# Hand three of the twelve per-block weight low-part subtractions of the FFN loop from the GpSimd engine to the Vector engine

A Trainium2 kernel in raw Bass, reviewed for correctness before it was run.

## The reference

~~~python
import jax, jax.numpy as jnp
from jax import lax
import numpy as np
D_MODEL = 1024
BATCH = 1
SEQ = 1024
DEPTH = 2
DEC_BATCH = 8
DEC_SEQ = 4
PAST_LEN = 4096
PAGE_SIZE = 128
N_HEADS = 8
NOPE_DIM = 64
ROPE_DIM = 32
V_DIM = 64
Q_LORA = 256
KV_LORA = 128
MLA_WIDTH = N_HEADS * V_DIM
GM_GROUPS = 8
GM_HEAD_DIM = 64
GM_WIDTH = GM_GROUPS * GM_HEAD_DIM
CHUNK = 128
IN_WIDTH = Q_LORA + KV_LORA + ROPE_DIM + 2 * GM_WIDTH
D_FF = 4 * D_MODEL
ROPE_THETA = 10000.0
EPS = 1e-6
Q_BLOCK = 128
ATTN_SCALE = (NOPE_DIM + ROPE_DIM) ** -0.5
NEG_INF = -1e30
kernel_name = "hybrid_mla_chunk_gmlp_decode_step"
def rmsnorm(x, g):
    xf = x.astype(jnp.float32)
    y = xf * lax.rsqrt(jnp.mean(xf * xf, axis=-1, keepdims=True) + EPS)
    return (y * g.astype(jnp.float32)).astype(x.dtype)
def rope(x, pos):
    half = ROPE_DIM // 2
    freqs = ROPE_THETA ** (-jnp.arange(half, dtype=jnp.float32) / half)
    ang = pos.astype(jnp.float32)[:, None] * freqs[None, :]
    cos = jnp.cos(ang)[None, :, None, :]
    sin = jnp.sin(ang)[None, :, None, :]
    x1 = x[..., :half].astype(jnp.float32)
    x2 = x[..., half:].astype(jnp.float32)
    out = jnp.concatenate([x1 * cos - x2 * sin, x2 * cos + x1 * sin], axis=-1)
    return out.astype(x.dtype)
def project(h, pos, w_in, q_norm, w_uq, kv_norm, w_uk, v_norm):
    z = jnp.einsum('btd,de->bte', h, w_in)
    s1 = Q_LORA
    s2 = s1 + KV_LORA
    s3 = s2 + ROPE_DIM
    s4 = s3 + GM_WIDTH
    q_lat, c_kv, k_pe, u, v = jnp.split(z, [s1, s2, s3, s4], axis=-1)
    q = jnp.einsum('btr,rhe->bthe', rmsnorm(q_lat, q_norm), w_uq)
    q_nope, q_pe = q[..., :NOPE_DIM], q[..., NOPE_DIM:]
    q_pe = rope(q_pe, pos)
    q_abs = jnp.einsum('bthn,chn->bthc', q_nope, w_uk)
    c_kv = rmsnorm(c_kv, kv_norm)
    k_pe = rope(k_pe[:, :, None, :], pos)[:, :, 0, :]
    v = rmsnorm(v, v_norm)
    return q_abs, q_pe, c_kv, k_pe, u, v
def latent_attention(q_abs, q_pe, c_kv, k_pe, q_pos, k_pos, w_uv):
    s = (jnp.einsum('bqhc,bkc->bhqk', q_abs, c_kv, preferred_element_type=jnp.float32)
         + jnp.einsum('bqhr,bkr->bhqk', q_pe, k_pe, preferred_element_type=jnp.float32)) * ATTN_SCALE
    mask = k_pos[None, :] <= q_pos[:, None]
    s = jnp.where(mask[None, None], s, NEG_INF)
    p = jax.nn.softmax(s, axis=-1).astype(c_kv.dtype)
    o_lat = jnp.einsum('bhqk,bkc->bqhc', p, c_kv)
    o = jnp.einsum('bqhc,chv->bqhv', o_lat, w_uv)
    return o.reshape(o.shape[0], o.shape[1], MLA_WIDTH)
def prompt_attention(q_abs, q_pe, c_kv, k_pe, w_uv):
    B, T = q_abs.shape[0], q_abs.shape[1]
    nb = T // Q_BLOCK
    qa = q_abs.reshape(B, nb, Q_BLOCK, N_HEADS, KV_LORA).transpose(1, 0, 2, 3, 4)
    qp = q_pe.reshape(B, nb, Q_BLOCK, N_HEADS, ROPE_DIM).transpose(1, 0, 2, 3, 4)
    k_pos = jnp.arange(T, dtype=jnp.int32)
    def one_block(args):
        qa_b, qp_b, i = args
        q_pos = i * Q_BLOCK + jnp.arange(Q_BLOCK, dtype=jnp.int32)
        return latent_attention(qa_b, qp_b, c_kv, k_pe, q_pos, k_pos, w_uv)
    o = lax.map(one_block, (qa, qp, jnp.arange(nb, dtype=jnp.int32)))
    return o.transpose(1, 0, 2, 3).reshape(B, T, MLA_WIDTH)
def chunk_gating(u, v, w_s, b_s):
    B, T = u.shape[0], u.shape[1]
    n_chunks = -(-T // CHUNK)
    pad = n_chunks * CHUNK - T
    vp = jnp.pad(v, ((0, 0), (0, pad), (0, 0))).reshape(B, n_chunks, CHUNK, GM_GROUPS, GM_HEAD_DIM)
    w = w_s * jnp.tril(jnp.ones((CHUNK, CHUNK), dtype=w_s.dtype))
    mixed = jnp.einsum('gij,bnjgd->bnigd', w, vp) + b_s.T[None, None, :, :, None]
    mixed = mixed.reshape(B, n_chunks * CHUNK, GM_WIDTH)[:, :T]
    return u * mixed
def trunk_layer(x, pos, attend, nm_pre, nm_post, w_in, q_norm, w_uq, kv_norm, w_uk, w_uv,
                v_norm, w_s, b_s, w_out, nf_pre, nf_post, w_up, w_down):
    h = rmsnorm(x, nm_pre)
    q_abs, q_pe, c_kv, k_pe, u, v = project(h, pos, w_in, q_norm, w_uq, kv_norm, w_uk, v_norm)
    a_out = attend(q_abs, q_pe, c_kv, k_pe, w_uv)
    g_out = chunk_gating(u, v, w_s, b_s)
    mix = jnp.einsum('bte,ed->btd', jnp.concatenate([a_out, g_out], axis=-1), w_out)
    x = x + rmsnorm(mix, nm_post)
    hf = jnp.einsum('btd,df->btf', rmsnorm(x, nf_pre), w_up)
    f = jnp.einsum('btf,fd->btd', jnp.square(jax.nn.relu(hf)), w_down)
    x = x + rmsnorm(f, nf_post)
    return x, c_kv, k_pe, v
def setup_inputs(seed: int = 0) -> dict:
    key = jax.random.key(seed)
    ks = jax.random.split(key, 24)
    n_pages = PAST_LEN // PAGE_SIZE
    n_phys = (DEC_BATCH * n_pages * 5) // 4
    f32 = jnp.float32
    def nrm(k, shape, scale=1.0):
        return jax.random.normal(k, shape, f32) * scale
    def gain(k, shape):
        return 1.0 + 0.1 * jax.random.normal(k, shape, f32)
    page_table = jax.random.permutation(ks[4], n_phys)[:DEC_BATCH * n_pages]
    page_table = page_table.reshape(DEC_BATCH, n_pages).astype(jnp.int32)
    return {
        "x_prompt": nrm(ks[0], (BATCH, SEQ, D_MODEL)),
        "x_sample": nrm(ks[1], (DEC_BATCH, DEC_SEQ, D_MODEL)),
        "cache_kv_latent": nrm(ks[2], (DEPTH, n_phys, PAGE_SIZE, KV_LORA)),
        "cache_k_rope": nrm(ks[3], (DEPTH, n_phys, PAGE_SIZE, ROPE_DIM)),
        "page_table": page_table,
        "norm_mix_pre": gain(ks[5], (DEPTH, D_MODEL)),
        "norm_mix_post": gain(ks[6], (DEPTH, D_MODEL)),
        "w_in": nrm(ks[7], (DEPTH, D_MODEL, IN_WIDTH), D_MODEL ** -0.5),
        "q_norm": gain(ks[8], (DEPTH, Q_LORA)),
        "w_uq": nrm(ks[9], (DEPTH, Q_LORA, N_HEADS, NOPE_DIM + ROPE_DIM), Q_LORA ** -0.5),
        "kv_norm": gain(ks[10], (DEPTH, KV_LORA)),
        "w_uk": nrm(ks[11], (DEPTH, KV_LORA, N_HEADS, NOPE_DIM), KV_LORA ** -0.5),
        "w_uv": nrm(ks[12], (DEPTH, KV_LORA, N_HEADS, V_DIM), KV_LORA ** -0.5),
        "v_norm": gain(ks[13], (DEPTH, GM_WIDTH)),
        "w_spatial": nrm(ks[14], (DEPTH, GM_GROUPS, CHUNK, CHUNK), CHUNK ** -0.5),
        "b_spatial": gain(ks[15], (DEPTH, GM_GROUPS, CHUNK)),
        "w_out": nrm(ks[16], (DEPTH, MLA_WIDTH + GM_WIDTH, D_MODEL), (MLA_WIDTH + GM_WIDTH) ** -0.5),
        "norm_ffn_pre": gain(ks[17], (DEPTH, D_MODEL)),
        "norm_ffn_post": gain(ks[18], (DEPTH, D_MODEL)),
        "w_ff_up": nrm(ks[19], (DEPTH, D_MODEL, D_FF), D_MODEL ** -0.5),
        "w_ff_down": nrm(ks[20], (DEPTH, D_FF, D_MODEL), D_FF ** -0.5),
    }
def reference(x_prompt, x_sample, cache_kv_latent, cache_k_rope, page_table,
              norm_mix_pre, norm_mix_post, w_in, q_norm, w_uq, kv_norm, w_uk, w_uv,
              v_norm, w_spatial, b_spatial, w_out, norm_ffn_pre, norm_ffn_post,
              w_ff_up, w_ff_down):
    B, T = x_prompt.shape[0], x_prompt.shape[1]
    DB, DT = x_sample.shape[0], x_sample.shape[1]
    past_len = page_table.shape[1] * PAGE_SIZE
    pos_prompt = jnp.arange(T, dtype=jnp.int32)
    pos_sample = past_len + jnp.arange(DT, dtype=jnp.int32)
    xp, xs = x_prompt, x_sample
    ckv_p, kpe_p, ckv_s, kpe_s, v_s = [], [], [], [], []
    for l in range(DEPTH):
        weights = (norm_mix_pre[l], norm_mix_post[l], w_in[l], q_norm[l], w_uq[l], kv_norm[l],
                   w_uk[l], w_uv[l], v_norm[l], w_spatial[l], b_spatial[l], w_out[l],
                   norm_ffn_pre[l], norm_ffn_post[l], w_ff_up[l], w_ff_down[l])
        xp, c_p, k_p, _ = trunk_layer(xp, pos_prompt, prompt_attention, *weights)
        past_c = cache_kv_latent[l][page_table].reshape(DB, past_len, KV_LORA)
        past_k = cache_k_rope[l][page_table].reshape(DB, past_len, ROPE_DIM)
        k_pos = jnp.arange(past_len + DT, dtype=jnp.int32)
        def sample_attention(q_abs, q_pe, c_kv, k_pe, w_uv_l, past_c=past_c, past_k=past_k, k_pos=k_pos):
            keys_c = jnp.concatenate([past_c, c_kv], axis=1)
            keys_k = jnp.concatenate([past_k, k_pe], axis=1)
            return latent_attention(q_abs, q_pe, keys_c, keys_k, pos_sample, k_pos, w_uv_l)
        xs, c_s, k_s, vrows = trunk_layer(xs, pos_sample, sample_attention, *weights)
        ckv_p.append(c_p.reshape(B, T // PAGE_SIZE, PAGE_SIZE, KV_LORA))
        kpe_p.append(k_p.reshape(B, T // PAGE_SIZE, PAGE_SIZE, ROPE_DIM))
        ckv_s.append(c_s)
        kpe_s.append(k_s)
        v_s.append(vrows)
    new_kv_latent_prompt = jnp.stack(ckv_p, axis=0)
    new_k_rope_prompt = jnp.stack(kpe_p, axis=0)
    new_kv_latent_sample = jnp.stack(ckv_s, axis=0)
    new_k_rope_sample = jnp.stack(kpe_s, axis=0)
    new_chunk_v_sample = jnp.stack(v_s, axis=0)
    return (xp, xs, new_kv_latent_prompt, new_k_rope_prompt, new_kv_latent_sample, new_k_rope_sample, new_chunk_v_sample)
_drawn_inputs = setup_inputs
def setup_inputs(seed=0):
    import zlib
    import numpy as np
    out = dict(_drawn_inputs(seed))
    spreads = {}
    factors = {'cache_k_rope': 4.425, 'q_norm': 5.904}
    for name, (base, spread) in spreads.items():
        noise = np.random.default_rng([zlib.crc32(name.encode()), seed]).standard_normal(out[name].shape)
        drawn = base * np.exp(spread * noise) if base else spread * noise
        out[name] = __import__('jax').numpy.asarray(drawn.astype(out[name].dtype))
    for name, factor in factors.items():
        out[name] = (out[name] * factor).astype(out[name].dtype)
    return out
~~~

## The kernel before

This version passed the check below.

Parts that the change does not touch are left out, as marked.

~~~python
from contextlib import ExitStack
import numpy as np
import concourse.bass as bass
from concourse import mybir
F32 = mybir.dt.float32
F32R = mybir.dt.float32r
I32 = mybir.dt.int32
ALU = mybir.AluOpType
ACT = mybir.ActivationFunctionType
AX = mybir.AxisListType
P = 128
D = 1024
KD = D // P
DEPTH = 2
SEQ = 1024
DB, DT = 8, 4
NS = DB * DT
TOK = SEQ + NS
NG, GW = 3, TOK // 3
NB = SEQ // P
HEADS, NOPE, ROPE, VD = 8, 64, 32, 64
QL, CL = 256, 128
GM = 512
GROUPS = 8
FF = 4096
FB = 8
PAST, PAGE = 4096, 128
PAGES = PAST // PAGE
N_PHYS = DB * PAGES * 5 // 4
SCALE = float((NOPE + ROPE) ** -0.5)
NEG = -1e30
EPS = 1e-6
TW = 1024
NX = KD * NG
Z_Q, Z_C, Z_K, Z_V, Z_U, NZ = 0, 2, 3, 4, 8, 12
UNITS_IN, UNITS_Q, UNITS_OUT, UNITS_UP, UNITS_DOWN = NZ, 8, KD, 4, KD
TILES_Q = 2
T_OUT = NZ + TILES_Q
TILES_LAYER = T_OUT + KD + FB * 8
SB = FB - 1
RB = SB - 1
N_DN, N_BODY, N_END = 6, 12, 9
OPS_STREAM = T_OUT - 2 + KD + 2 + N_DN + 1 + RB * N_BODY + N_END
RAW_TILES = T_OUT - 4 + KD + 4 + 4
UNITS_LAYER = UNITS_IN + UNITS_OUT + UNITS_UP + UNITS_DOWN
HB, HW = TOK // 2, TOK // 4
TURN = (0, 3, 2, 1)
PRODUCTS = [(2, 1, (2, 2), True, (1, 1)), (0, 2, (3, 5), False, (0, 1)), (1, 0, (1, 1), True, (0, 0)),
            (0, 3, (6, 6), False, (0, 1)), (1, 1, (7, 7), False, (1, 1)), (0, 2, (8, 8), False, (1, 0)),
            (1, 0, (9, 9), True, (0, 0))]
PH = 4
HIDS, HIDS_BODY = 9, 7
UPS = [(2, 0, 1, 1, True), (0, 0, 0, 0, True), (1, 1, 1, 0, False), (0, 0, 1, 1, False),
       (1, 1, 0, 1, True), (0, 1, 1, 0, False), (1, 0, 1, 0, False)]
UH = 2 * len(UPS)
T_1, T_2, B_22, T_3, T_4 = range(5)
G_MIX_PRE, G_MIX_POST, G_FFN_PRE, G_FFN_POST, G_Q, G_C, G_V, NGAIN = 0, 8, 16, 24, 32, 34, 35, 39
C_TRIG, C_ID, C_TRI, C_TRIL, C_NEW, C_WD = 0, TOK, TOK + P, TOK + 2 * P, TOK + 3 * P, TOK + 3 * P + 2 * NS
C_ROW = C_WD + NS
C_ALL = C_ROW + 1
QUADS, QB = DB // 4, 4
CHUNKS = PAST // 512
STEPS = QUADS * CHUNKS
CBUFS = 3
PAIRS = HEADS // 2
KQ = NOPE + ROPE
EARLY = 3
JOBS = [(u, j) for u in range(PAIRS) for j in ([0, 7, 1, 6, 2, 5, 3, 4] if u < PAIRS - 1 else [4, 3, 5, 2, 6, 1, 7, 0])]
HALVES = 2 * len(JOBS)
K_AT = {19: (2, 0), 23: (2, 1), 35: (3, 0), 39: (3, 1)}
# ... lines 71 to 95 left out
RING, RING_AT = ring_table()
RING_ACT = sum(row[1] == "act" for row in RING)
RING_DVE = len(RING) - RING_ACT
# ... lines 99 to 126 left out
def build(nc, xT, wst, gains, pre, wuq, wuk, wuv, wsp, bsp, cache_c, cache_k, pages, consts,
          yT, o_cp, o_kp, o_cs, o_ks, o_vs, x_spill):
    with ExitStack() as ctx:
        def sb(name, shape, dt=F32):
            return ctx.enter_context(nc.sbuf_tensor(name, shape, dt))
        def sem(name):
            return ctx.enter_context(nc.semaphore(name))
        with nc.sbuf_tensor("x2", [P, KD, TOK], F32) as x2:
            pass
        with nc.sbuf_tensor("free_a", [P, 4 * TOK], F32) as free_a:
            pass
        hh = sb("hh", [P, KD, TOK], F32R)
        with nc.sbuf_tensor("free_b", [P, 4 * TOK], F32) as free_b:
            pass
        with nc.sbuf_tensor("hl_raw", [P, KD, TOK], F32) as hl_raw:
            pass
        hl = sb("hl", [P, KD, TOK], F32R)
        with nc.sbuf_tensor("x", [P, KD, TOK], F32) as x:
            pass
        with nc.sbuf_tensor("scratch", [P, KD * TOK], F32) as scr:
# ... lines 147 to 149 left out
        with nc.sbuf_tensor("z_low", [P, 10 * TOK], F32) as z_low:
            with nc.sbuf_tensor("zw", [P, 2, TOK], F32R) as zw:
# ... lines 152 to 161 left out
        with nc.sbuf_tensor("cw", [P, 2, TOK], F32R) as cw:
# ... lines 163 to 175 left out
        hq = nc.dram_tensor("h_quarters", (5, 2, P, 4 * HB), F32, kind="Internal").ap()
        tq = nc.dram_tensor("t_quarters", (2, P, 4 * HB), F32, kind="Internal").ap()
# ... lines 178 to 182 left out
        nxt = [z[:, 8 + u, 0:TW] for u in range(2)]
        a11, a12, a21, a22 = t0[:, 0:TW], cn[:, :, :].rearrange("p t n -> p (t n)")[:, 0:TW], sacc[:, 0:TW], t1[:, 0:TW]
        s4 = raw[:, 0, :]
        u11, u12, u21, u22, us4 = a21, a12, raw[:, 0, :], raw[:, 1, :], a11
        b11, b12 = z[:, 8:10, 0:HB], z[:, 8:10, HB:TOK]
        b21, b22 = z[:, 10:12, 0:HB], z[:, 10:12, HB:TOK]
# ... lines 189 to 220 left out
        psum = ctx.enter_context(nc.psum_tensor("psum", [P, 8, 512], F32))
        ps = [psum[:, i, :] for i in range(8)]
        S = {}
# ... lines 224 to 239 left out
        SQ_TILES = 1 + 0 + 3 + 5 + 7 + 3 + 7
# ... lines 241 to 328 left out
        up_a12 = count("up_a12", 32 * SB)
        dn_hi = count("dn_hi", 5 + N_BODY * RB + 5)
        s2_new = count("s2_new", 2 * SB)
        s3_new = count("s3_new", 2 * SB)
# ... lines 333 to 404 left out
        def _(sp):
# ... lines 406 to 412 left out
            for l in range(DEPTH):
# ... lines 414 to 543 left out
                down0, up1 = base + 4, base + 8
                quarter_in(a11, down0, 0, 0, dn_a11)
                quarter_in(a12, down0, 0, 1, dn_a12)
                quarter_in(a21, down0, 1, 0, dn_q)
                quarter_in(a22, down0, 1, 1, dn_q)
                sp.wait_ge(hl_new.sem, at.whole(hl_new, KD))
                keep(B_22, 1, hq3_out)
# ... lines 551 to 576 left out
                def weights_of(tile, again, first):
                    quarter_in(a22, tile + 4, 1, 1, dn_q, 0)
                    quarter_in(a21, tile + 4, 1, 0, dn_q)
                    if first:
                        sp.wait_ge(t_lo.sem, at.value(t_lo, 2))
                        keep(T_2, 1, hq3_out)
                    quarter_in(a11, tile + 4, 0, 0, dn_a11, 2)
                    quarter_in(a12, tile + 4, 0, 1, dn_a12, 3)
                    if first:
                        sp.wait_ge(t_lo.sem, at.value(t_lo, 3))
# ... lines 587 to 593 left out
                    quarter_in(u12, tile + 8, 0, 1, up_a12, 11)
                    at.step(split, N_BODY)
                weights_of(up1, up1 + 8, True)
                with sp.Fori(0, RB - 1) as i:
                    at.enter(i, {split: N_BODY})
                    weights_of(i * 8 + (base + 16), (i + 1) * 8 + (base + 16), False)
                    at.leave(RB - 1)
# ... lines 601 to 628 left out
            sp.wait_ge(s_copied, 1)
            store(1, 0, 4)
            sp.wait_ge(s_copied, 2)
            store(2, 0, 2)
            made(16)
            store(2, 4, 8)
            made(18)
            store(2, 2, 4)
            sp.wait_ge(s_out, 16 * 7)
            sp.wait_ge(outs.sem, DEPTH * outs.per)
            sp.wait_ge(vs_out.sem, DEPTH * vs_out.per)
            sp.wait_ge(x_stored.sem, DEPTH * x_stored.per)
        @block.gpsimd
        def _(pool):
            pool.memset(ones[:, :], 1.0).then_inc(s_init, 1)
            pool.memset(eps[:, :], EPS).then_inc(s_init, 1)
            pool.memset(stat[:, 30:31], 0.0).then_inc(split.sem, 2)
            pool.memset(stat[:, 31:32], 0.0).then_inc(wfree.sem, 2)
            pool.memset(stat[:, 62:63], 0.0).then_inc(fsq_free.sem, 2)
            for l in range(DEPTH):
                at = Pos(l)
                def split_one(s, src):
                    pool.wait_ge(wfree.sem, at.value(wfree, -1))
                    at.step(wfree)
                    pool.tensor_tensor(wh[:, s, :], src, ones[:, 0:1].to_broadcast([P, TW]), ALU.mult)
                    pool.drain()
                    pool.tensor_tensor(wl[:, s, :], src, wh[:, s, :].bitcast(F32),
                                       ALU.subtract).then_inc(split.sem, 1)
                    at.step(split)
                def split_tile(s, loads=1):
                    at.step(raw_in[s], 16 * loads)
                    pool.wait_ge(raw_in[s].sem, at.value(raw_in[s]))
                    split_one(s, raw[:, s, :])
                def low_one(s, src):
                    at.step(dn_hi)
                    pool.wait_ge(dn_hi.sem, at.value(dn_hi))
                    pool.tensor_tensor(wl[:, s, :], src, wh[:, s, :].bitcast(F32),
                                       ALU.subtract).then_inc(split.sem, 1)
                    at.step(split)
                    at.step(wfree)
                def low_elsewhere():
                    at.step(dn_hi)
                    at.step(split)
                    at.step(wfree)
                def sum_1(left, right, loaded, free=None, n=0):
                    at.step(loaded, 64)
                    pool.wait_ge(loaded.sem, at.value(loaded))
                    pool.tensor_tensor(left, left, right, ALU.add)
                    pool.drain()
                    if free is not None:
                        pool.wait_ge(free.sem, at.value(free, n))
                    pool.tensor_tensor(cw[:, 0, 0:TW], left, ones[:, 0:1].to_broadcast([P, TW]), ALU.mult)
                    pool.drain()
                    pool.tensor_tensor(cw[:, 1, 0:TW], left, cw[:, 0, 0:TW].bitcast(F32),
                                       ALU.subtract).then_inc(cw_full.sem, 1)
                    pool.drain()
                def sum_2(left, right, loaded):
                    at.step(loaded, 32)
                    pool.wait_ge(loaded.sem, at.value(loaded))
                    pool.tensor_tensor(left, left, right, ALU.subtract).then_inc(s2_new.sem, 1)
                    pool.drain()
                def sum_3(left, right):
                    pool.drain()
                    pool.tensor_tensor(left, right, left, ALU.subtract).then_inc(s3_new.sem, 1)
                    pool.drain()
                def sum_4(out, left, right, loaded, signal=True):
                    at.step(loaded, 32)
                    pool.drain()
                    pool.wait_ge(loaded.sem, at.value(loaded))
                    ins = pool.tensor_tensor(out, left, right, ALU.subtract)
                    if signal:
                        ins.then_inc(s4_new.sem, 1)
                    pool.drain()
                def next_ups():
                    sum_2(u21, u11, up_a11)
                def last_sum():
                    low_one(0, u11)
                    sum_4(us4, u12, u21, up_a12)
                def block_parts():
                    low_one(1, u21)
                    sum_3(u21, u22)
                    sum_1(a21, a22, dn_q, up_full, 2)
                    low_elsewhere()
                    low_elsewhere()
                    sum_2(a21, a11, dn_a11)
                    low_one(0, u21)
                    sum_4(s4, a12, a21, dn_a12)
                    low_elsewhere()
                    at.step(up_full, UH)
                    low_one(0, s4)
                    low_one(1, a11)
                    sum_1(u21, u22, up_q, dn_full, PH)
                    low_one(0, a21)
                    sum_3(a21, a22)
                    low_one(1, a21)
                    low_one(0, a22)
                    next_ups()
                    low_one(1, a12)
                    at.step(dn_full, 28)
                    last_sum()
                def split_tiles(n):
                    with pool.Fori(0, n // 2) as i:
                        at.enter(i, {split: 2, wfree: 2, raw_in[0]: 16, raw_in[1]: 16})
                        for s in range(2):
                            split_tile(s)
                        at.leave(n // 2)
                def gate(t):
                    at.step(mix_free)
                    pool.wait_ge(mix_free.sem, at.value(mix_free))
                    w = P if t < NB else NS
                    uu = z[:, Z_U:Z_U + 4, t * P:t * P + w]
                    pool.tensor_tensor(uu, uu, gt[:, t % 2, :, 0:w], ALU.mult).then_inc(gated.sem, 1)
                def gather(c):
                    at_rows = bass.IndirectOffsetOnAxis(ap=krows[:, c:c + 1], axis=0)
                    pool.indirect_dma_start(rks[c % CBUFS], None, cache_k.rearrange("(g f) n -> g (f n)", f=4),
                                            at_rows).then_inc(rope_in[c % CBUFS].sem, 16)
                def taken_elsewhere():
                    at.step(split, 2)
                    at.step(wfree, 2)
                    at.step(raw_in[0], 16)
                    at.step(raw_in[1], 16)
                if l == 0:
                    split_tiles(2)
                else:
                    taken_elsewhere()
                split_tiles(NZ - 4)
                split_tile(0, 4)
                split_tile(1, 8)
                taken_elsewhere()
                for t in range(NB + 1):
                    gate(t)
                pool.wait_ge(rows_new.sem, at.value(rows_new, 1))
                pool.wait_ge(gate_l.sem, at.value(gate_l, NB + 1))
                for c in range(STEPS):
                    if c >= CBUFS:
                        pool.wait_ge(rk_new.sem, at.value(rk_new, c - CBUFS + 1))
                    gather(c)
                at.step(raw_in[0], 16)
                pool.wait_ge(raw_in[0].sem, at.value(raw_in[0]))
                pool.wait_ge(t_full.sem, at.value(t_full, len(RING)))
                at.step(wfree)
                pool.tensor_tensor(zw[:, 0, 0:TW], raw[:, 0, :], ones[:, 0:1].to_broadcast([P, TW]), ALU.mult)
                pool.drain()
                pool.tensor_tensor(zw[:, 1, 0:TW], raw[:, 0, :], zw[:, 0, 0:TW].bitcast(F32),
                                   ALU.subtract).then_inc(split.sem, 1)
                at.step(split)
                split_tile(1)
                split_tiles(KD - 6)
                split_tile(0)
                at.step(split)
                at.step(wfree)
                at.step(raw_in[1], 16)
                taken_elsewhere()
                sum_1(a21, a22, dn_q)
                sum_2(a21, a11, dn_a11)
                pool.wait_ge(split.sem, at.value(split, -1))
                sum_4(s4, a12, a21, dn_a12, False)
                split_one(0, s4)
                split_one(1, a11)
                sum_1(u21, u22, up_q, dn_full, PH)
                low_one(0, a21)
                sum_3(a21, a22)
                low_one(1, a21)
                low_one(0, a22)
                low_one(1, a12)
                at.step(dn_full, 28)
                pool.wait_ge(tr_dve.sem, at.value(tr_dve, 3))
                pool.wait_ge(xq_new.sem, at.value(xq_new, 4))
                pool.tensor_tensor(part_of(x2, 1, 1), part_of(x2, 1, 1), part_of(hl_raw, 1, 1),
                                   ALU.subtract).then_inc(tr_pool.sem, 1)
                next_ups()
                last_sum()
                block_parts()
                with pool.Fori(0, RB - 1) as i:
                    at.enter(i, {split: N_BODY, wfree: N_BODY, dn_hi: N_BODY, dn_full: 28, up_full: UH, dn_q: 64, dn_a11: 32,
                                 dn_a12: 32, up_q: 64, up_a11: 32, up_a12: 32})
                    block_parts()
                    at.leave(RB - 1)
                low_one(1, u21)
                sum_3(u21, u22)
                low_elsewhere()
                low_elsewhere()
                low_one(0, u21)
                low_elsewhere()
                split_tile(0)
                split_tile(1)
                split_tile(0)
                at.step(split)
# ... lines 817 to 820 left out
        def _(act):
# ... lines 822 to 899 left out
            for l in range(DEPTH):
# ... lines 901 to 1109 left out
                def high_down(s, n, src):
                    act.wait_ge(wfree.sem, at.value(wfree, n - 2))
                    act.activation(wh[:, s, :], src, ACT.Copy).then_inc(dn_hi.sem, 1)
                def hidden_parts(ups):
                    at.step(wfree, ups)
# ... lines 1115 to 1141 left out
                    high_hid(0, both, b21)
                    high_down(0, 5, a22)
                    high_t(0, 1, hq1_out, 16)
                    high_down(1, 6, a12)
                    at.step(up_a11, 32)
                    act.wait_ge(up_a11.sem, at.value(up_a11))
# ... lines 1148 to 1213 left out
                def both_halves(first):
# ... lines 1215 to 1235 left out
                    act.wait_ge(dn_a11.sem, at.value(dn_a11))
                    weight(7, a11)
                    square_of(b21)
                    high_sum(3, both, 0, b12)
# ... lines 1240 to 1244 left out
                    high_sum(2, both, 2 * PH, b12)
                    weight(10, a22)
                    act.wait_ge(dn_full.sem, at.value(dn_full, 3 * PH))
                    high_hid(0, both, b21)
                    weight(11, a12)
                    at.step(up_a11, 32)
                    act.wait_ge(up_a11.sem, at.value(up_a11))
                    weight(12, u11)
                    at.step(up_full, UH)
                    at.step(dn_full, 28)
                    at.step(wfree, N_BODY)
                at.step(wfree, T_OUT - 2 + KD)
                hidden_parts(2)
                both_halves(True)
                with act.Fori(0, RB - 1) as i:
                    at.enter(i, {act_new: 4, hid_h: HIDS_BODY, h_sum: 4, dn_full: 28, up_full: UH, s2_new: 2, s3_new: 2, s4_new: 2,
                                 wfree: N_BODY, up_a11: 32, up_a12: 32, dn_a11: 32, hq1_in: 96, hq3_in: 64})
                    both_halves(False)
                    at.leave(RB - 1)
# ... lines 1264 to 1321 left out
        def _(dve):
# ... lines 1323 to 1355 left out
            for l in range(DEPTH):
# ... lines 1357 to 1626 left out
                dve.wait_ge(vs_out.sem, at.value(vs_out, 16))
                take_key(0, 0)
                take_key(0, 1)
                take_vals(1)
                take_vals(3)
                low_w(0, at.whole(w_hi, 1))
                paged_ropes()
                take_vals(5)
                low_w(1, at.whole(w_hi, 2))
                maxima(0)
                maxima(1)
                take_key(1, 0)
                take_key(1, 1)
                normalise(0)
                take_vals(7)
                for i in range(HALVES):
                    k, ph, c = i // 2, i % 4, i // 4
                    big = JOBS[k][1] >= 4
                    if i % 2 == 0 and k > 0:
                        take_o(k - 1)
                    if big:
                        take_pt(i)
                    if i + 1 < HALVES:
                        normalise(i + 1)
                    if ph == 0 and c > 0:
                        take_ropes(c)
                    if ph == 1:
                        take_keys(c, 2)
                        if c == 0:
                            dve.wait_ge(outs.sem, at.value(outs, 64))
                            take_ropes(c)
                    if i + 2 < HALVES:
                        maxima(i + 2)
                    if ph == 0:
                        if c > 0:
                            step_out(c - 1)
                        if c % CHUNKS == 0:
                            new_max(c // CHUNKS)
                    if ph == 2:
                        step_max(c)
                        if c % CHUNKS == 0:
                            new_out(c // CHUNKS)
                    if ph == 3:
                        if i in K_AT and K_AT[i][1] == 1:
                            more_keys(K_AT[i][0])
                        step_sum(c)
                take_o(len(JOBS) - 1)
                step_out(STEPS - 1)
                dve.wait_ge(uv_hi.sem, at.value(uv_hi, 1))
                dve.tensor_tensor(hl[:, 0:4, SEQ:TOK], ps[6][:, 0:P].rearrange("p (u n) -> p u n", u=4),
                                  hh[:, 0:4, SEQ:TOK].bitcast(F32), ALU.subtract).then_inc(uv_new.sem, 1)
                for m in range(UNITS_OUT - 2):
                    if m == UNITS_OUT - 3:
                        low_w(1, at.whole(w_hi, 3))
                    accumulate(m)
                    if m == 2:
                        at.step(nxt_in, 32)
                        dve.wait_ge(nxt_in.sem, at.value(nxt_in))
                        scale_next(gn[:, G_FFN_PRE:G_FFN_PRE + KD])
                at.step(acc_full, UNITS_OUT)
                after_f(0, 1)
                at.step(x_loaded, 16)
                dve.wait_ge(x_loaded.sem, at.value(x_loaded))
                new_x(0, 0, x)
                after_f(1, 1)
                new_x(0, 1, x)
                new_x(1, 0, x)
                after_f(2, 1)
                new_x(1, 1, x)
                for h in range(2):
                    new_x(2, h, x)
                sums(KD)
                low_w(0, at.whole(w_hi, 4))
                low_h(range(EARLY), gn[:, G_FFN_PRE:G_FFN_PRE + KD])
                root()
                def parts_of(first, second=False):
                    def ups_of():
                        low_weight(2, us4)
                        low_weight(3, u12)
                        for u in range(2):
                            added(3, 1, 0, 1, u)
                        relu_of(b12, 1)
                        if second:
                            low_t(1)
                        for u in range(2):
                            added(4, 1, 0, 0, u)
                        relu_of(b11, 0)
                        if second:
                            low_t(0)
                        low_weight(5, u22)
                        at.step(dn_hi, N_BODY)
                        added(5, 0, 1, 1, 0)
                        squares_done(2)
                        less(b12, b12, b11, both).then_inc(h_sum.sem, 1)
                        added(5, 0, 1, 1, 1)
                        relu_of(b22, 1)
                        low(1, both, b12)
                        last_relu(0)
                        squares_done(1)
                        low(2, both, b22)
                        last_relu(1)
                        at.step(up_full, UH)
                        at.step(up_act, 6)
                    def relu(j):
                        at.step(acc_full)
                        dve.wait_ge(acc_full.sem, at.value(acc_full))
                        dve.scalar_tensor_tensor(out=groups(z[:, 8 + j, :]), in0=acc(j), scalar=0.0,
                                                 in1=groups(rinv[:, :]), op0=ALU.max,
                                                 op1=ALU.mult).then_inc(acc_free.sem, 1)
                        dve.drain()
                        dve.memset(stat[:, 25:26], 0.0).then_inc(act_new.sem, 1)
                    def squares_done(n):
                        at.step(h_sq, n)
                        dve.wait_ge(h_sq.sem, at.value(h_sq))
                    def less(out, a, b, ks):
                        return dve.tensor_tensor(out[:, ks, :], a[:, ks, :], b[:, ks, :], ALU.subtract)
                    def low(t, ks, src):
                        at.step(hid_h)
                        dve.wait_ge(hid_h.sem, at.value(hid_h))
                        dve.tensor_tensor(hid_of(t, hidl)[:, ks, :], src[:, ks, :], hid_of(t, hidh)[:, ks, :].bitcast(F32),
                                          ALU.subtract).then_inc(hid_l.sem, 1)
                    def take(f, units):
                        i, half = PRODUCTS[f][4]
                        for u in units:
                            at.step(dn_full)
                            dve.wait_ge(dn_full.sem, at.value(dn_full))
                            part = quarter(4 * i + u, half)
                            if first and (i, half) not in [product[4] for product in PRODUCTS[:f]]:
                                ins = dve.tensor_copy(part, dn_banks(u))
                            else:
                                ins = dve.tensor_tensor(part, dn_banks(u), part, ALU.add)
                            ins.then_inc(dn_free.sem, 1)
                    both, one, two = slice(0, 2), slice(0, 1), slice(1, 2)
                    if not first:
                        ups_of()
                        less(b12, b22, b12, both).then_inc(h_sum.sem, 1)
                        take(0, TURN[:2])
                        low(0, both, b11)
                        take(0, TURN[2:])
                        dve.drain()
                        less(b11, b12, b11, both).then_inc(h_sum.sem, 1)
                        take(1, TURN[:2])
                        low(3, both, b12)
                        take(1, TURN[2:])
                        squares_done(1)
                        less(b12, b21, b12, both).then_inc(h_sum.sem, 1)
                        take(2, TURN)
                        low(1, both, b11)
                        take(3, TURN)
                        low(2, both, b12)
                        take(4, TURN)
                        low(0, both, b21)
                        take(5, TURN)
                        take(6, TURN)
                        dve.drain()
                        return
                    relu(0)
                    relu(1)
                    low_h(range(EARLY, KD), gn[:, G_FFN_PRE:G_FFN_PRE + KD])
                    low_w(1, at.whole(w_hi, 5))
                    dve.drain()
                    squares_done(2)
                    less(b12, b12, b11, both).then_inc(h_sum.sem, 1)
                    low(0, both, b11)
                    low(1, both, b12)
                    relu(2)
                    low(2, one, b22)
                    relu(3)
                    squares_done(1)
                    less(b12, b22, b12, one).then_inc(h_sum.sem, 1)
                    take(0, TURN[:2])
                    low(2, two, b22)
                    take(0, TURN[2:])
                    low(3, one, b12)
                    take(1, TURN[:2])
                    less(b11, b12, b11, one)
                    dve.drain()
                    less(b12, b21, b12, one)
                    squares_done(1)
                    less(b12, b22, b12, two).then_inc(h_sum.sem, 1)
                    low(3, two, b12)
                    dve.drain()
                    less(b11, b12, b11, two).then_inc(h_sum.sem, 1)
                    take(1, TURN[2:])
                    less(b12, b21, b12, two).then_inc(h_sum.sem, 1)
                    raw_t(2, part_of(hl_raw, 0, 1), part_of(x2, 0, 1), part_of(hl_raw, 0, 1))
                    low(1, both, b11)
                    take(2, TURN[:2])
                    raw_t(3, part_of(x2, 0, 1), part_of(hl_raw, 1, 1), part_of(x2, 0, 1))
                    take(2, TURN[2:])
                    raw_t(3, part_of(hl_raw, 1, 1), part_of(hl_raw, 1, 1), part_of(hl_raw, 0, 1))
                    low(2, both, b12)
                    take(3, TURN)
                    low(0, both, b21)
                    take(4, TURN)
                    low_t(0)
                    take(5, TURN)
                    take(6, TURN)
                    dve.drain()
                    low_t(1)
                    at.step(dn_hi, 5)
                def low_weight(n, src):
                    dve.wait_ge(dn_hi.sem, at.value(dn_hi, n))
                    dve.tensor_tensor(wl[:, n % 2, :], src, wh[:, n % 2, :].bitcast(F32),
                                      ALU.subtract).then_inc(split.sem, 1)
                def raw_t(n, out, left, right):
                    dve.wait_ge(xq_new.sem, at.whole(xq_new, n))
                    dve.drain()
                    dve.tensor_tensor(out, left, right, ALU.subtract).then_inc(tr_dve.sem, 1)
                def low_t(kh):
                    at.step(t_hi)
                    dve.wait_ge(t_hi.sem, at.value(t_hi))
                    dve.tensor_tensor(part_of(hl, kh, 1), part_of(hl_raw, kh, 1), part_of(hh, kh, 1).bitcast(F32),
                                      ALU.subtract).then_inc(t_lo.sem, 1)
                def added(f, st, row, half, u):
                    dve.wait_ge(up_full.sem, at.value(up_full, 2 * f + u + 1))
                    if f == 3:
                        dve.wait_ge(up_act.sem, at.value(up_act, 5 + u))
                    part = quarter(8 + 2 * row + u, half)
                    dve.tensor_tensor(part, up_banks(st, u), part, ALU.add).then_inc(up_dve.sem, 1)
                def relu_of(part, half):
                    dve.drain()
                    dve.scalar_tensor_tensor(out=part, in0=part, scalar=0.0, in1=rinv_of(half, 2), op0=ALU.max,
                                             op1=ALU.mult).then_inc(act_new.sem, 1)
                def last_relu(u):
                    dve.wait_ge(up_full.sem, at.value(up_full, 13 + u))
                    dve.scalar_tensor_tensor(out=quarter(10 + u, 0), in0=up_banks(0, u), scalar=0.0,
                                             in1=rinv[:, 0:HB].rearrange("p (q n) -> p q n", q=2), op0=ALU.max,
                                             op1=ALU.mult).then_inc(up_dve.sem, 1)
                    if u:
                        dve.drain()
                        dve.memset(stat[:, 25:26], 0.0).then_inc(act_new.sem, 1)
                def block_of():
                    def low(row, half, part):
                        at.step(hid_h)
                        dve.wait_ge(hid_h.sem, at.value(hid_h))
                        own = (slice(0, P), slice(2 * row, 2 * row + 2), slice(HB * half, HB * half + HB))
                        dve.tensor_tensor(hidl[own], part, hidh[own].bitcast(F32), ALU.subtract).then_inc(hid_l.sem, 1)
                        at.step(hid_l)
                    low_weight(2, us4)
                    low_weight(3, u12)
                    for u in range(2):
                        added(3, 1, 0, 1, u)
                    relu_of(b12, 1)
                    for u in range(2):
                        added(4, 1, 0, 0, u)
                    relu_of(b11, 0)
                    low_weight(5, u22)
                    at.step(dn_hi, 5)
                    added(5, 0, 1, 1, 0)
                    low(0, 1, b12)
# ... lines 1878 to 1904 left out
                with dve.Fori(0, RB - 1) as i:
                    at.enter(i, {up_full: UH, up_act: 6, hid_h: HIDS_BODY, h_sq: 4, dn_full: 28, dn_hi: N_BODY})
                    parts_of(False)
                    at.leave(RB - 1)
# ... lines 1909 to 1953 left out
        def _(pe):
# ... lines 1955 to 1974 left out
            for l in range(DEPTH):
# ... lines 1976 to 2451 left out
                def downs(early=False):
                    for f, (s, t, ready, fresh, _) in enumerate(PRODUCTS):
# ... lines 2454 to 2460 left out
                        else:
                            at.step(cw_full)
                            pe.wait_ge(cw_full.sem, at.value(cw_full))
                            high, low = cw[:, 0, :], cw[:, 1, :]
                        for u in TURN:
                            if f:
                                pe.wait_ge(dn_free.sem, at.value(dn_free, 1 - PH))
# ... lines 2468 to 2471 left out
                            at.step(dn_free)
                            waits = u == TURN[0] and ready[1] > ready[0]
                            if u == TURN[0]:
                                pe.wait_ge(hid_l.sem, at.value(hid_l, ready[0]))
                            steps = [(q, k) for k in range(2) for q in range(2)] if waits else [(q, k) for q in range(2) for k in range(2)]
# ... lines 2477 to 2527 left out
                with pe.Fori(1, RB) as i:
                    at.enter(i - 1, {split: N_BODY, wfree: N_BODY, hid_l: HIDS_BODY, dn_free: 28, cw_full: 2, up_act: 6, up_dve: 8,
                                     hq1_in: 96, hq3_in: 64})
                    ups()
# ... lines 2532 to 2596 left out
def _constants():
    pos = np.concatenate([np.arange(SEQ), np.tile(PAST + np.arange(DT), DB)]).astype(np.float32)
# ... lines 2599 to 2618 left out
def kernel(**inputs):
# ... lines 2620 to 2629 left out
    def tiles(m, n):
        L, K, N = m.shape
# ... lines 2632 to 2658 left out
    ins = [nc.dram_tensor(k, v.shape, mybir.dt.from_np(v.dtype), kind="ExternalInput").ap() for k, v in arrays.items()]
    shapes = {"yT": (KD, P, TOK), "o_cp": (DEPTH, NB, P, CL), "o_kp": (DEPTH, NB, P, ROPE), "o_cs": (DEPTH, NS, CL),
              "o_ks": (DEPTH, NS, ROPE), "o_vs": (DEPTH, NS, GM)}
    outs = [nc.dram_tensor(k, s, F32, kind="ExternalOutput").ap() for k, s in shapes.items()]
    spill = nc.dram_tensor("x_spill", (KD, P, TOK), F32, kind="Internal").ap()
# ... lines 2664 to 2671 left out
~~~

## The change

In each steady-state FFN block, twelve weight quarters are split into a high part made by ScalarE and a low part that GpSimd mostly subtracts out. The change moves the low parts of weights 7 (`a11`), 10 (`a22`) and 11 (`a12`) to VectorE, next to weights 2, 3 and 5, which it already handles. GpSimd keeps its counters level with `low_elsewhere()`, and VectorE advances `dn_hi` once, at the end of the block. The aim is to shorten the GpSimd stream and slot the extra subtractions between PSUM evacuations.

~~~diff
--- before.py
+++ after.py
@@ -715,16 +715,16 @@
                     sum_4(s4, a12, a21, dn_a12)
                     low_elsewhere()
                     at.step(up_full, UH)
                     low_one(0, s4)
-                    low_one(1, a11)
+                    low_elsewhere()
                     sum_1(u21, u22, up_q, dn_full, PH)
                     low_one(0, a21)
                     sum_3(a21, a22)
                     low_one(1, a21)
-                    low_one(0, a22)
+                    low_elsewhere()
                     next_ups()
-                    low_one(1, a12)
+                    low_elsewhere()
                     at.step(dn_full, 28)
                     last_sum()
                 def split_tiles(n):
                     with pool.Fori(0, n // 2) as i:
@@ -1713,9 +1713,8 @@
                         relu_of(b11, 0)
                         if second:
                             low_t(0)
                         low_weight(5, u22)
-                        at.step(dn_hi, N_BODY)
                         added(5, 0, 1, 1, 0)
                         squares_done(2)
                         less(b12, b12, b11, both).then_inc(h_sum.sem, 1)
                         added(5, 0, 1, 1, 1)
@@ -1761,8 +1760,9 @@
                         ups_of()
                         less(b12, b22, b12, both).then_inc(h_sum.sem, 1)
                         take(0, TURN[:2])
                         low(0, both, b11)
+                        low_weight(7, a11)
                         take(0, TURN[2:])
                         dve.drain()
                         less(b11, b12, b11, both).then_inc(h_sum.sem, 1)
                         take(1, TURN[:2])
@@ -1773,12 +1773,17 @@
                         take(2, TURN)
                         low(1, both, b11)
                         take(3, TURN)
                         low(2, both, b12)
-                        take(4, TURN)
+                        take(4, TURN[:2])
+                        low_weight(10, a22)
+                        take(4, TURN[2:])
                         low(0, both, b21)
-                        take(5, TURN)
+                        take(5, TURN[:2])
+                        low_weight(11, a12)
+                        take(5, TURN[2:])
                         take(6, TURN)
+                        at.step(dn_hi, N_BODY)
                         dve.drain()
                         return
                     relu(0)
                     relu(1)
~~~

## The check

The check is the build for the chip, then a run in the instruction-level simulator with its race detector on. The run must end, and the outputs must be finite and agree with the reference within bounds. The ways it can end:

A. it passes
B. a data race: two accesses to the same memory (SBUF, PSUM or DRAM) that nothing orders, a PSUM bank conflict among them
C. a semaphore race: a wait that different increments can meet, or an increment or clear that is not ordered with a wait and can change what the wait sees
D. deadlock or hang: instructions wait on each other for ever, whether the build finds the cycle, the simulator stops, or the run times out
E. NaN or inf turns up in an output or on the way
F. wrong values: finite, but they differ from the reference by more than the check allows
G. a read of memory that was never written or still holds another tile's data, or an access out of bounds
H. the build refuses the kernel: no space, an operand or instruction that the hardware rules do not allow, or a check of the builder such as low-precision accumulation
I. the chip stops the program with an error

## The review, before the run

**Numbering and slots.** Counting `block_parts`, the weights are 1 u21, 2 us4, 3 u12, 4 u21, 5 u22, 6 s4, 7 a11, 8 a21, 9 a21, 10 a22, 11 a12, 12 u11. The three replaced calls are exactly 7, 10 and 11. `low_weight` uses slot `n % 2`, which gives 1, 0, 1, the same slots as the removed `low_one(1, a11)`, `low_one(0, a22)`, `low_one(1, a12)`.

**Counts.** `low_elsewhere` steps `dn_hi`, `split` and `wfree` once each, as `low_one` did. `split` still receives 12 increments per body: six from GpSimd and six from VectorE. `at.step(dn_hi, N_BODY)` moves from `ups_of` to the end of the non-first branch. `ups_of` is called only there, so `low_weight(7)`, `(10)` and `(11)` still count from the body's base. The VectorE loop already lists `dn_hi: N_BODY`. The total 5 + 12·RB + 5 is unchanged.

**`wl`/`wh` reuse.** ScalarE's high part n waits for `wfree` n-2, and VectorE waits for `dn_hi` n, so the slot is free of its previous matmuls. ScalarE's next write to the same `wh` slot waits for the PE to finish weight n, and the PE first waited for that `split`. Safe.

**Source buffers.**
- `a11` is also `us4`, which GpSimd writes in `last_sum`. Before that it waits for `dn_hi` 12, hence `wfree` 10, hence the PE past weight 7. Safe.
- `a12` is also `u12`, reloaded by `quarter_in(u12, ..., up_a12, 11)`. The visible reloads use the last argument as a `split` count, so this one follows low part 11.
- `a22` is reloaded with argument 0 of the next body, after all twelve.
- Load visibility for `a22` and `a12` reaches VectorE through GpSimd's sums, ScalarE and `dn_hi`. For `a11` it goes through ScalarE's own `dn_a11` wait.

**Deadlock.**
- Weight 7 needs PE weight 5 finished and `dn_a11` loaded. Both precede the down products, and VectorE has already signalled the second `h_sum`.
- `take(0, TURN[2:])` after it is needed only by later units of product 1.
- Weight 10 needs product 3 finished. Weight 11 needs product 4 finished and ScalarE's `high_hid(0, both, b21)`. Neither depends on a later VectorE instruction.
- Weight 12 needs `up_a11`, released at about `split` 9. No cycle found.

**Order of `split` increments: least trusted.** Two engines add to one counter, and the PE and SP read it as a sequence.
- 9 before 10: `take(4, TURN[:2])` proves that product 4 started, so GpSimd's 9 has landed.
- 10 before 11: same engine.
- 6 before 7: `low_weight(7, a11)` follows only `take(0, TURN[:2])`. That product uses `cw`, so nothing visible orders it after GpSimd's 6.
- 7 before 8, and 11 before 12: the slot rule names `wfree` n-2; whether that also reaches n-1 was not traced.

With a product of 48 matmuls of 264 columns at about 5.5 µs, high part 6 can start when up-product 5 ends. GpSimd's low part then lands about 3.5 µs later. VectorE's 7 waits for half of down-product 0, at least 8 µs after the same point. Low part 11 should land before product 5 ends or shortly after. GpSimd's 12 comes at least 3 µs after that end: one ScalarE copy plus one GpSimd pass. Low part 8 likewise trails the end of product 1. The simulated order should therefore be the intended one.

The old version had the same shape. DVE's 5 waits for high part 5, which the slot rule ties only to `wfree` 3, and no visible line orders it after GpSimd's 4. 1 against 2 is similar. That version passed, which suggests that the checker accepts this discipline, although hidden ScalarE code might order those pairs.

**Numerics.** Same subtraction, same operands, fp32 inputs, output to the same F32R tile. No PSUM layout or shape changes. VectorE gains about 3.6 µs in a body of roughly 75 µs.

Chances: A 0.75, B 0.08, C 0.10, D 0.03, E 0.005, F 0.02, G 0.005, H 0.005, I 0.005.

Forecast: A.

## The result

The version failed with a semaphore race.

~~~text
SemaphoreRace: DVE (I-9649) increments semaphore 102:split from 37 to 38 and is not ordered after SP (I-2135)'s wait for it >= 37, which can be met by Pool (I-5306) (incremented it to 37) and also by this update: on hardware the wait may pass after either.
~~~

## The repair

A later version passed the same check. Against the failing version:

~~~diff
--- before.py
+++ after.py
@@ -710,19 +710,19 @@
                     sum_1(a21, a22, dn_q, up_full, 2)
                     low_elsewhere()
                     low_elsewhere()
                     sum_2(a21, a11, dn_a11)
                     low_one(0, u21)
                     sum_4(s4, a12, a21, dn_a12)
                     low_elsewhere()
                     at.step(up_full, UH)
                     low_one(0, s4)
-                    low_elsewhere()
+                    low_one(1, a11)
                     sum_1(u21, u22, up_q, dn_full, PH)
                     low_one(0, a21)
                     sum_3(a21, a22)
                     low_one(1, a21)
                     low_elsewhere()
                     next_ups()
                     low_elsewhere()
                     at.step(dn_full, 28)
                     last_sum()
@@ -1755,19 +1755,18 @@
                             else:
                                 ins = dve.tensor_tensor(part, dn_banks(u), part, ALU.add)
                             ins.then_inc(dn_free.sem, 1)
                     both, one, two = slice(0, 2), slice(0, 1), slice(1, 2)
                     if not first:
                         ups_of()
                         less(b12, b22, b12, both).then_inc(h_sum.sem, 1)
                         take(0, TURN[:2])
                         low(0, both, b11)
-                        low_weight(7, a11)
                         take(0, TURN[2:])
                         dve.drain()
                         less(b11, b12, b11, both).then_inc(h_sum.sem, 1)
                         take(1, TURN[:2])
                         low(3, both, b12)
                         take(1, TURN[2:])
                         squares_done(1)
                         less(b12, b21, b12, both).then_inc(h_sum.sem, 1)
                         take(2, TURN)
~~~

## Which parts matter

Each of these was run through the same check:

- only the part of the repair at lines 719 to 719 (from `low_elsewhere()`) of the failing version: failed with a semaphore race, as before
- only the part of the repair at lines 1764 to 1764 (from `low_weight(7, a11)`) of the failing version: deadlocked ("DeadlockException: Deadlock detected! / simulate(): machine quiescent with 19 timeline(s) still parked — deadlock: /   core 0 I-16803: parked on SemWait { wait: SyncWait { sync_type: semaphore, id: 102, ant_name: Some("split"), wait_mode: sem_ge_imm, wait_value: Some(38), wait_reg: None }, receive_overhead_ns: 12 }")

## Why

**The fault.** Weight 7's low part moved from GpSimd to VectorE. Weight 6's low part stayed on GpSimd, and both add 1 to `split`. Readers treat the counter as a sequence, so 6 must land before 7, and nothing makes that so.

**Which values.** Counted along the GpSimd stream in layer 0, with its steps for VectorE's increments:
- `split` starts at 2, from the memset of `stat[:, 30:31]`.
- The tiles up to the down weights add 14 and then 8, giving 24.
- Two `split_one` and four `low_one` calls give 30.
- `low_one(0, u11)` in `last_sum` gives 31.

In the first `block_parts()` the weights are therefore 32, 33 and so on. `low_one(0, s4)`, weight 6, is 37. Weight 7 is 38. These are the message's two increments: Pool to 37, DVE from 37 to 38.

**The wait.** The SP instruction is not among the printed lines. Its value fits a reload of `raw[:, 0, :]`, which is both `s4` and `u21`. The load of `u21` that `sum_1(u21, u22, up_q, dn_full, PH)` awaits has to follow weight 6's read of `s4`. That is inference.

**Why no order exists.** `low_weight(7, a11)` waits for `dn_hi` 7.
- That reaches ScalarE, `dn_a11`, and `wfree` 5.
- ScalarE's earlier high part of weight 6 reads `s4`, which reaches back to GpSimd's `sum_4`. That is just before GpSimd's low part 6, one step short.
- The preceding `take(0, TURN[:2])` needs down product 0. That product uses `cw`, made by an earlier `sum_1`, not weight 6.

So VectorE's update could itself be the one that makes 37. In the run the order was the intended one. The checker still objected, because the wait could be met by either increment.

**The repair.** It restores `low_one(1, a11)` on GpSimd and removes `low_weight(7, a11)` from VectorE. Increments 6 and 7 then come from one engine in program order. A wait for 37 can no longer be met by 7 alone. That cures the cause rather than silencing the check.

**The parts.** Both lines are needed.
- With only the GpSimd line, VectorE's unordered increment is still there, and weight 7 is signalled twice. It raced as before.
- With only the VectorE line removed, nobody signals weight 7. On GpSimd, `low_one(0, s4)` makes 37, then `low_elsewhere()` advances only the bookkeeping. The run parked on `split` at 38.

In that deadlock, GpSimd's next increment of `split` in code order is `low_one(0, a21)`, behind `sum_1(u21, u22, up_q, dn_full, PH)`. The message does not name the engine parked on 38 or show why GpSimd does not get that far.

**Unrelated lines.** Weights 10 and 11 on VectorE, the split `take(4)` and `take(5)`, and the later `at.step(dn_hi, N_BODY)` all stay in the passing version. Weight 10 is ordered by `take(4, TURN[:2])`. By slot order, product 4 uses weight 9, so GpSimd's 9 has landed.

**Not settled.** No printed line orders VectorE's 11 before GpSimd's 12, or GpSimd's 4 before VectorE's 5. Both pairs are in versions that passed, so an ordering may lie in lines left out. The race is shown at one value; later trips have the same code but no message for them was printed.

## On a chip

It could do harm: if VectorE's increment came first, SP's wait for 37 would pass before GpSimd finished weight 6's low part, and if that wait guards the reload of `raw[:, 0, :]`, `s4` could be overwritten while being read. This rests on the tool's words "on hardware the wait may pass after either", on the code, and on the Trainium skill's "Trainium Architecture — The Big Picture", which says the engines run in parallel and synchronise only through semaphores. No chip run is shown, so how often the order would flip is unknown.

## The review in hindsight

The review found the exact pair and then argued it away. It wrote "6 before 7: `low_weight(7, a11)` follows only `take(0, TURN[:2])`. That product uses `cw`, so nothing visible orders it after GpSimd's 6." That was the fault, and C got 0.10.

The step that went wrong was to rest the forecast on "The simulated order should therefore be the intended one.", which was itself right. It estimated 3.5 µs against 8 µs. A race detector asks whether an order is enforced, not which event came first; the message itself reports Pool at 37 before DVE at 38.

The second step was "That version passed, which suggests that the checker accepts this discipline". That took missing visible edges for missing edges, although the same paragraph admits hidden ScalarE code might order those pairs. For 6 and 7 the printed lines came close to settling it: the chain back from `dn_hi` 7 ends at `sum_4`, just before low part 6.

The review also left "7 before 8" open, where the printed `dn_free` wait and the slot rule close it. By slot order weight 6 is down product 1. Its last two units wait on `dn_free` from `take(0, TURN[2:])`, which follows `low_weight(7, a11)` on VectorE. GpSimd's 8 needs `wfree` 6, so it comes after.

Its arguments for weight 10 and for the totals agree with the passing version.

## What to carry to other kernels

When work that increments a shared counter moves to another engine, check every neighbouring pair n and n+1 that now comes from two engines, and name the wait that makes n+1 follow n. A slot rule that proves no more than n-2, or an estimate that n is faster, is not such a wait; this checker refused the pair although the increments came in the intended order. If no wait can be named, keep the pair on one engine, as the repair did, and change the signalling and non-signalling sides together: one half alone raced, the other deadlocked.
